# A change to a kernel

A Trainium2 kernel in raw Bass. Each change is traced through the code before it is run; then its result is given, and at the end why.

## The inputs

From the reference program:

~~~python
D_MODEL = 1024
BATCH = 1
SEQ = 256
DEPTH = 1
DEC_BATCH = 1
DEC_SEQ = 512
PAST_LEN = 128
GRID_W = 64
MIX_WIDTH = D_MODEL
NA_HEADS = 8
NA_HEAD_DIM = 64
NA_WIDTH = NA_HEADS * NA_HEAD_DIM
NA_ROWS = 8
NA_COLS = 16
RET_HEADS = 4
RET_HEAD_DIM = 128
RET_WIDTH = RET_HEADS * RET_HEAD_DIM
RET_CHUNK = 128
ROPE_BASE = 10000.0
IN_COLS = 3 * NA_WIDTH + 4 * RET_WIDTH
PEER_HEADS = 8
PEER_QDIM = 256
PEER_HALF = PEER_QDIM // 2
N_KEYS = 128
N_EXPERTS = N_KEYS * N_KEYS
PEER_TOPK = 16
PEER_BLOCK = 128
EPS = 1e-6
kernel_name = 'hymba_na_retnet_peer_encoder'
_drawn_inputs = setup_inputs
def setup_inputs(seed: int = 0) -> dict:
    key = jax.random.key(seed)
    ks = jax.random.split(key, 16)
    f32 = jnp.float32
    base = 1.0 - 2.0 ** (-5.0 - jnp.arange(RET_HEADS, dtype=f32))
    logit = jnp.log(base) - jnp.log1p(-base)
    return {
        'x_prompt': jax.random.normal(ks[0], (BATCH, SEQ, D_MODEL), f32),
        'x_sample': jax.random.normal(ks[1], (DEC_BATCH, DEC_SEQ, D_MODEL), f32),
        'norm1_g': 1.0 + 0.02 * jax.random.normal(ks[2], (DEPTH, D_MODEL), f32),
        'w_in': jax.random.normal(ks[3], (DEPTH, D_MODEL, IN_COLS), f32) * D_MODEL ** -0.5,
        'na_rpb': 0.1 * jax.random.normal(ks[4], (DEPTH, NA_HEADS, 2 * NA_ROWS - 1, 2 * NA_COLS - 1), f32),
        'ret_decay_fwd': logit[None, :] + 0.1 * jax.random.normal(ks[5], (DEPTH, RET_HEADS), f32),
        'ret_decay_bwd': logit[None, :] + 0.1 * jax.random.normal(ks[6], (DEPTH, RET_HEADS), f32),
        'ret_norm_g': 1.0 + 0.02 * jax.random.normal(ks[7], (DEPTH, RET_WIDTH), f32),
        'w_out': jax.random.normal(ks[8], (DEPTH, MIX_WIDTH, D_MODEL), f32) * MIX_WIDTH ** -0.5,
        'norm2_g': 1.0 + 0.02 * jax.random.normal(ks[9], (DEPTH, D_MODEL), f32),
        'peer_w_q': jax.random.normal(ks[10], (DEPTH, D_MODEL, PEER_HEADS * PEER_QDIM), f32) * D_MODEL ** -0.5,
        'peer_sub_keys': jax.random.normal(ks[11], (DEPTH, PEER_HEADS, 2, N_KEYS, PEER_HALF), f32) * PEER_HALF ** -0.5,
        'peer_u': jax.random.normal(ks[12], (DEPTH, N_EXPERTS, D_MODEL), f32) * D_MODEL ** -0.5,
        'peer_v': 0.5 * jax.random.normal(ks[13], (DEPTH, N_EXPERTS, D_MODEL), f32),
        'final_g': 1.0 + 0.02 * jax.random.normal(ks[14], (D_MODEL,), f32),
    }
def setup_inputs(seed=0):
    import zlib
    import numpy as np
    out = dict(_drawn_inputs(seed))
    spreads = {}
    factors = {}
    for name, (base, spread) in spreads.items():
        noise = np.random.default_rng([zlib.crc32(name.encode()), seed]).standard_normal(out[name].shape)
        drawn = base * np.exp(spread * noise) if base else spread * noise
        out[name] = __import__('jax').numpy.asarray(drawn.astype(out[name].dtype))
    for name, factor in factors.items():
        out[name] = (out[name] * factor).astype(out[name].dtype)
    return out
~~~

## The kernel

This version passes the check below. Parts that the changes do not touch are left out, as marked.

~~~python
import math
from contextlib import ExitStack
import concourse.bass as bass
import numpy as np
from concourse import mybir
F32 = mybir.dt.float32
F32R = mybir.dt.float32r
U32 = mybir.dt.uint32
ALU = mybir.AluOpType
ACT = mybir.ActivationFunctionType
AX = mybir.AxisListType
P = 128
D_MODEL = 1024
SEQ, DEC_SEQ = 256, 512
NT = (SEQ + DEC_SEQ) // P
TOK = NT * P
HALF = TOK // 2
TPH = NT // 2
KD = D_MODEL // P
# ... lines 20 to 23 left out
PEER_HEADS, TOPK, N_KEYS = 8, 16, 128
EPS = 1e-6
SEQS = [(0, SEQ // P), (SEQ // P, DEC_SEQ // P)]
C_NA_QK, C_NA_V, C_RET_QK, C_RET_V, C_RET_G, C_OUT, C_WQ, C_END = 0, 8, 12, 20, 24, 28, 36, 52
RING = 4
AHEAD = 3
# ... lines 30 to 36 stand in the diff
UNITS = NA_HEADS * NT
NEG = -1e30
def seq_of(tile):
    return 0 if tile < SEQS[1][0] else 1
# ... lines 41 to 48 left out
def encoder_program(nc, a):
    KB = 1024
    base0 = -(-nc.sbuf_base // 32) * 32
    ctx = ExitStack()
    with ctx:
# ... lines 54 to 57 left out
        def sem(name):
            return ctx.enter_context(nc.semaphore(name))
        ht_hi = sb("ht_hi", 0, [P, KD, TOK], F32R)
        ht_lo = sb("ht_lo", 24 * KB, [P, KD, TOK], F32R)
        at = 48 * KB
        small = {}
        for name, cols in (("ident", 128), ("iota", 128), ("g1", KD), ("g2", KD), ("dec_f", 4), ("dec_b", 4),
# ... lines 65 to 74 left out
        raw = sb("raw", A0 + 24 * KB, [P, RING, 1024])
        sp_hi = sb("sp_hi", A0 + 40 * KB, [P, RING, 1024], F32R)
# ... lines 77 to 91 left out
        rot_sin = sb("rot_sin", W0, [P, 2, HALF])
# ... lines 93 to 115 left out
        early_lo = sb("early_lo", A0 + 48 * KB, [P, 2, 1024], F32R)
        early_g = sb("early_g", W0 + 8 * KB, [P, 2, HALF])
# ... lines 118 to 126 left out
        chosen = sb("chosen", T0 + 4160, [P, 3, P])
        idx_t = sb("idx_t", T0 + 5888, [P, 3, 2, P])
        stage = sb("stage", A0 + 56 * KB, [P, N_KEYS, P])
        hot_a = sb("hot_a", A0 + 16 * KB, [P, HOT, 4, P])
        hot_b = sb("hot_b", T0 + 8960, [P, HOT, 4, P])
        v_hi = sb("v_hi", A0 + 40 * KB, [P, 4, 1024], F32R)
        u_hi = sb("u_hi", A0 + 56 * KB, [P, 4, 1024], F32R)
        u_lo = sb("u_lo", A0 + 72 * KB, [P, 4, 1024], F32R)
        fgain = sb("fgain", A0 + 88 * KB, [P, D_MODEL])
        junk2 = sb("junk2", A0 + 92 * KB, [P, D_MODEL])
        g_in = sb("g_in", W0, [P, 2, HALF])
        act_g = sb("act_g", W0 + 3 * KB, [P, 2, HALF])
        w_f = sb("w_f", W0 + 6 * KB, [P, 2, HALF])
        w_hi = sb("w_hi", W0 + 9 * KB, [P, 2, HALF], F32R)
        w_lo = sb("w_lo", W0 + 12 * KB, [P, 2, HALF], F32R)
        v_lo = sb("v_lo", W0 + 15 * KB, [P, 4, 1024], F32R)
        split = {"u": (u_hi, u_lo), "v": (v_hi, v_lo)}
        ps = ctx.enter_context(nc.psum_tensor("ps", [P, 8, 512], F32))
        S = {n: sem(n) for n in (
            "pool_const", "const_in", "x_in0", "x_in1", "mid_in", "late_in", "raw_in0", "raw_in1", "raw_in2", "raw_in3",
            "hi_ready", "lo_ready", "v_used", "ss_done", "ms_ready", "rms_ready", "src_ready", "tr_done",
            "hi_evac", "lo_evac", "t_done", "t_evac", "v_done", "v_evac", "band_in0", "band_in1", "band_ready",
            "na_scored", "na_max", "na_exp", "na_turned", "na_copied", "na_summed", "na_out",
            "rot_mm", "rot_c", "rot_s", "rot_done", "decay_arg", "decay_ready", "ret_qk_done", "ret_att",
# ... lines 151 to 157 stand in the diff
        x_in = [S["x_in0"], S["x_in1"]]
        band_in = [S["band_in0"], S["band_in1"]]
        park, x2_in = [S["park0"], S["park1"]], [S["x2_in0"], S["x2_in1"]]
# ... lines 161 to 166 stand in the diff
        def half_of(e):
            return e // 2 % 2
        def slot_of(e):
            return 2 * (e // 4 % 2) + e % 2
        def positive(n):
            return not isinstance(n, int) or n > 0
        def tile_cols(t):
            return slice(t * P, (t + 1) * P)
        def half_cols(m):
            return slice(m * HALF, (m + 1) * HALF)
# ... lines 177 to 197 left out
        def _(sp):
            for t in range(NT):
                sp.dma_start(mix[:, t, :], a["x"][t]).then_inc(x_in[t // TPH], 16)
            def load_chunk(c):
                if c >= RING:
                    sp.wait_ge(S["lo_ready"], c - RING + 1)
                sp.dma_start(raw[:, c % RING, :], a["front"][c]).then_inc(raw_in[c % RING], 16)
# ... lines 205 to 213 left out
            def load_u(row, par):
                sp.dma_start(raw[:, par, :], a["experts"][row, 0]).then_inc(u_in[par], 16)
            def load_v(row, par):
                sp.dma_start(raw[:, 2 + par, :], a["experts"][row, 1]).then_inc(v_in[par], 16)
            for par in range(2):
# ... lines 219 to 225 stand in the diff
            def load_x2(m):
                tiles = slice(m * TPH, m * TPH + TPH)
                sp.dma_start(x2[:, tiles, :], a["x2_park"][:, tiles, :]).then_inc(x2_in[m], 16)
            def load_scores(t):
                sp.dma_start(s_cur[:, :, :], a["scores"][t]).then_inc(S["s_in"], 16)
            sp.wait_ge(S["sc_done"], 4 * NT)
            load_scores(1)
            def store_gates(t, first, n, done):
# ... lines 234 to 264 stand in the diff
            def load_gates(i, e, par):
                sp.dma_start(g_in[:, par, :], a["gates"][row_of(i, e), :, half_cols(half_of(e))]
                             ).then_inc(gate_in[par], 16)
            def load_act(i, e, par):
                sp.dma_start(act_g[:, par, :], a["early"][row_of(i, e), half_of(e)]).then_inc(act_in[par], 16)
            for e in range(2):
                load_act(0, e, e)
            sp.wait_ge(S["g_first"], 16)
            sp.wait_ge(S["g_out"], 16 * GATE_STORES)
            for e in range(2):
                load_gates(0, e, e)
            for par in range(2):
                sp.wait_ge(S["v_lo"], par + 1)
                load_v(2 + par, par)
            load_x2(1)
            def step(i, e, early, end=False):
                r, par = e % 4 // 2, e % 2
                row = i * 4 + (2 * (e // 4) + 2 + r)
                if not (end and e >= 6):
                    sp.wait_ge(S["w_ready"], i * 8 + (e + 1))
                    load_gates(i, e + 2, par)
                    if early and not (end and e >= 6):
                        load_act(i, e + 2, par)
                if par == 0 and not early and not (end and e >= 0):
                    sp.wait_ge(S["u_lo"], row + 1)
                    load_u(row + 2, r)
                if par == 1 and not (end and not early):
                    sp.wait_ge(S["v_lo"], row + 1)
                    load_v(row + 2, r)
            for e in range(8):
                step(0, e, True)
                if e in (1, 3, 5):
                    store_gates(NT - 1, (e + 1) // 2 * PART, PART, S["g_first"])
            with sp.Fori(1, 3) as i:
                for e in range(8):
                    step(i, e, True)
            for par in range(2):
                sp.wait_ge(S["u_lo"], EARLY + par + 1)
                load_u(EARLY + 2 + par, par)
            sp.wait_ge(S["g_first"], 16 * STORES)
            with sp.Fori(3, EARLY_ITERS - 1) as i:
                for e in range(8):
                    step(i, e, True)
            for e in range(8):
                step(EARLY_ITERS - 1, e, early=e < 6)
            with sp.Fori(EARLY_ITERS, ITERS - 1) as i:
                for e in range(8):
                    step(i, e, False)
            for e in range(8):
                step(ITERS - 1, e, False, end=True)
# ... lines 315 to 319 left out
        def _(pool):
            steps = Steps(pool, S["pool_step"])
            steps.add(pool.memset(s["ident"][:, :], 0.0))
# ... lines 323 to 325 left out
            pool.affine_select(out=s["ident"][:, :], in_=s["ident"][:, :], compare_op=ALU.not_equal, fill=1.0,
# ... lines 327 to 347 left out
            for r in range(16):
                if r >= 2:
                    pool.wait_ge(S["rot_done"], r - 1)
                pool.tensor_tensor(rot_cos[:, r % 2], ret_qk[:, r // 2, half_cols(r % 2)],
                                   cos[:, half_cols(r % 2)], ALU.mult).then_inc(S["rot_c"], 1)
# ... lines 353 to 358 left out
            pool.dma_start(keys_t[:, :, :], a["keys"]).then_inc(S["keys_in"], 16)
            def decode(t):
                pool.wait_ge(S["tk_pos"], t + 1)
                keys = tif[:, t % 2].rearrange("p (h two) k -> p h two k", two=2)
                for k, one in enumerate((one1, one2)):
                    o4 = one[:, :, :].rearrange("p (h k) j -> p h k j", h=PEER_HEADS)
                    pool.tensor_tensor(o4, o4, keys[:, :, k, None, :].broadcast_to([P, PEER_HEADS, TOPK, TOPK]),
                                       ALU.mult).then_inc(S["one_ready"], 1)
# ... lines 367 to 399 stand in the diff
            def rows_lo(i, pair, early):
                for r in range(2):
                    row, slot = i * 4 + (2 * pair + 2 + r), 2 * (1 - pair) + r
                    if not early:
                        lo("u", row, r, slot)
                    lo("v", row, r, slot)
            for pair in range(2):
                rows_lo(0, pair, True)
            pool.wait_ge(S["g_first"], 16 * STORES)
            for r in range(2):
                lo("u", EARLY + r, r, r)
            pool.dma_start(fgain[:, :], a["fgain"].partition_broadcast(P)).then_inc(S["fg_in"], 16)
            with pool.Fori(1, EARLY_ITERS) as i:
                for pair in range(2):
                    rows_lo(i, pair, True)
            with pool.Fori(EARLY_ITERS, ITERS - 1) as i:
                for pair in range(2):
                    rows_lo(i, pair, False)
            rows_lo(ITERS - 1, 0, False)
        @block.scalar
        def _(act):
            def hi(c):
                act.wait_ge(raw_in[c % RING], 16 * (c // RING + 1))
                if c >= RING:
                    act.wait_ge(*used(c - RING))
                act.activation(sp_hi[:, c % RING], raw[:, c % RING], ACT.Copy).then_inc(S["hi_ready"], 1)
            def squares(n, m, ready):
# ... lines 427 to 434 left out
                cols = slice(NT * n + m * TPH, NT * n + m * TPH + TPH)
                act.activation(s["rms"][:, cols], s["ms"][:, cols], ACT.Sqrt).then_inc(S["rms_ready"], 1)
            def turned_hi(n, t, gain):
# ... lines 438 to 441 left out
                for k in range(KD):
                    src = ps[:, 2 + 2 * (tt % 2) + k // 4, tile_cols(k % 4)]
                    last = act.activation(ht_hi[:, k, tile_cols(t)], src, ACT.Copy, scale=gain[:, k:k + 1])
                last.then_inc(S["hi_evac"], 1)
            def heads_hi(t, k0, ready, n, done):
                act.wait_ge(ready, n)
                last = act.activation(ht_hi[:, k0:k0 + 4, tile_cols(t)],
                                      ps[:, t % 2, :].rearrange("p (k n) -> p k n", k=4), ACT.Copy)
                last.then_inc(done, 1)
            def t_out(c, m, dst):
                n = t_number(c, m)
                act.wait_ge(S["t_done"], n + 1)
                act.activation(dst[:, half_cols(m)], ps[:, n % 2, 0:HALF], ACT.Copy).then_inc(S["t_evac"], 1)
# ... lines 455 to 461 left out
            act.wait_ge(S["lg_arg"], 1)
            act.activation(s["lgt"][:, 8:16], s["lgt"][:, 16:24], ACT.Exp).then_inc(S["lg_exp"], 1)
# ... lines 464 to 469 left out
            for t in range(NT):
                act.wait_ge(S["v_done"], t + 1)
                act.activation(mix[:, t, WIDTH:], ps[:, 2 + t, :], ACT.Copy).then_inc(S["v_evac"], 1)
            for n in range(UNITS + 2):
# ... lines 474 to 480 left out
                if 1 <= n <= UNITS:
# ... lines 482 to 486 left out
                    act.activation(na_pt[:, u % 2, 0:L], ps[:, 4 + u % 2, 0:L], ACT.Copy
                                   ).then_inc(S["na_copied"], 1)
                c = C_RET_QK + n // 6
                if n < UNITS and n % 6 == 1:
                    hi(c + AHEAD)
# ... lines 492 to 495 left out
            for g in range(2):
                for c in range(C_RET_V + 4 * g, C_RET_G + 4 * g):
                    if c + AHEAD < C_OUT:
                        hi(c + AHEAD)
                for t in range(NT):
                    act.wait_ge(S["v_done"], NT * (g + 1) + t + 1)
                    if g == 0:
                        act.activation(ret_v[:, t], ps[:, 2 + t, :], ACT.Copy).then_inc(S["v_evac"], 1)
                    else:
                        act.activation(ret_gate[:, t], ps[:, 2 + t, :], ACT.Silu).then_inc(S["gate_silu"], 1)
            for c in range(C_OUT, C_OUT + AHEAD):
                hi(c)
# ... lines 508 to 511 left out
            for r, (h, q) in enumerate(ret_units):
# ... lines 513 to 518 left out
                act.activation(mix[:, t0:t0 + n, WIDTH + h * P:WIDTH + (h + 1) * P],
                               ps[:, 6 + r % 2, 0:n * P].rearrange("p (t e) -> p t e", t=n),
# ... lines 521 to 523 left out
            hi(C_OUT + AHEAD)
            for t in range(NT):
                heads_hi(t, 4, S["tr_done"], NT + t + 1, S["hi_evac"])
            for c in range(C_OUT + 1, C_WQ):
                hi(c + AHEAD)
# ... lines 529 to 532 left out
            for c, m in first_order(C_WQ) + [(c, m) for c in range(C_WQ + 2, C_END) for m in range(2)]:
                if ((c, m) in ((C_WQ, 0), (C_WQ + 1, 1)) or m == 0 and c >= C_WQ + 2) and c + AHEAD < C_END:
                    hi(c + AHEAD)
                t_out(c, m, q_t[:, c - C_WQ, :])
# ... lines 537 to 556 stand in the diff
            for t in range(NT):
                if t >= 3:
                    act.wait_ge(park[(t - 1) % 2], 16 * ((t - 1) // 2))
                for g in range(4):
# ... lines 561 to 594 stand in the diff
                    act.wait_ge(S["a_done"], i * 8 + (e + 1))
                    act.wait_ge(S["w_ready"], i * 8 + (e - 1))
                    act.activation(act_g[:, par], ps[:, 6 + par, 0:HALF], ACT.Gelu_apprx_tanh
                                   ).then_inc(S["gelu_done"], 1)
                act.wait_ge(S["w_ready"], i * 8 + (e + 1))
                if positive(i * 24 + 3 * (e - 1)):
                    act.wait_ge(S["y_done"], i * 24 + 3 * (e - 1))
                act.activation(w_hi[:, par], w_f[:, par], ACT.Copy).then_inc(S["w_hi_ready"], 1)
                if not (end and e >= 4):
                    n, slot = i * 32 + 16 * (e // 4 + 2), 2 * (1 - e // 4) + r
                    if par == 0 and not early:
                        hi("u", r, n, slot)
                    if par == 1:
                        hi("v", r, n, slot)
            for e in range(8):
                step(0, e, True)
            act.wait_ge(S["g_first"], 16 * STORES)
            for r in range(2):
                hi("u", r, 16 * (EARLY // 2 + 1), r)
            with act.Fori(1, EARLY_ITERS) as i:
                for e in range(8):
                    step(i, e, True)
            with act.Fori(EARLY_ITERS, ITERS - 1) as i:
                for e in range(8):
                    step(i, e, False)
            for e in range(8):
                step(ITERS - 1, e, False, end=True)
# ... lines 622 to 624 left out
        def _(pe):
            def exact(out, lhs, rhs, start, stop):
                for k, (l, r) in enumerate(((lhs[0], rhs[0]), (lhs[0], rhs[1]), (lhs[1], rhs[0]))):
                    last = pe.matmul(out, l, r, start=start and k == 0, stop=stop and k == 2,
                                     skip_group_check=True)
                return last
            def turn(n, t):
# ... lines 632 to 636 left out
                for k in range(KD):
                    last = pe.transpose(ps[:, bank + k // 4, tile_cols(k % 4)], h_tile[:, t % 2, tile_cols(k)],
                                        s["ident"][:, :])
# ... lines 640 to 738 left out
            def ret_scores(r):
                h, q = ret_units[r]
                t0, nt = SEQS[q]
                for k in range(nt):
# ... lines 743 to 745 left out
                    pe.matmul(ps[:, 2 + n % 4, 0:nt * P], ret_qk[:, 4 + h, tile_cols(t0 + k)],
# ... lines 747 to 749 left out
            for r, (h, q) in enumerate(ret_units):
                if r + 1 < len(ret_units):
                    ret_scores(r + 1)
                if r < NT:
                    if r >= 2:
                        pe.wait_ge(S["na_lo"], r - 1)
                    for k in range(4):
                        last = pe.transpose(ps[:, r % 2, tile_cols(k)], mix[:, r, tile_cols(k)],
                                            s["ident"][:, :])
# ... lines 759 to 764 left out
                for t in range(nt):
                    for k in range(nt):
                        last = pe.matmul(ps[:, 6 + r % 2, tile_cols(t)], att[:, r % 2, k, tile_cols(t)],
                                         ret_v[:, t0 + k, h * P:(h + 1) * P], start=k == 0, stop=k == nt - 1,
                                         skip_group_check=True)
# ... lines 770 to 775 left out
            for t in range(NT):
# ... lines 777 to 779 left out
                for k in range(4):
                    last = pe.transpose(ps[:, t % 2, tile_cols(k)], mix[:, t, (4 + k) * P:(5 + k) * P],
                                        s["ident"][:, :])
# ... lines 783 to 786 left out
                    pe.wait_ge(S["v_evac"], 3 * NT)
                v_chunk(c)
            first_chunks(2, C_WQ)
            for c in range(C_WQ + 2, C_END):
# ... lines 791 to 857 stand in the diff
                pe.wait_ge(S["u_lo"], row_of(i, e) + 1)
                pe.wait_ge(S["gelu_done"], i * 8 + (e - 1))
                for k in range(KD):
                    w = slice(k * P, (k + 1) * P)
                    last = exact(ps[:, 6 + par, 0:HALF], (u_hi[:, slot, w], u_lo[:, slot, w]),
                                 (ht_hi[:, k, half_cols(half_of(e))], ht_lo[:, k, half_cols(half_of(e))]),
                                 k == 0, k == KD - 1)
                last.then_inc(S["a_done"], 1)
            def add_experts(i, e):
# ... lines 867 to 869 left out
                for t in range(TPH):
                    w = (w_hi[:, par, tile_cols(t)], w_lo[:, par, tile_cols(t)])
                    if par == 0 and positive(i * 12 + (3 * (e // 2) - 2 + t)):
                        pe.wait_ge(S["y_added"], i * 12 + (3 * (e // 2) - 2 + t))
                    for c in range(2):
                        cols = slice(c * 512, c * 512 + 512)
# ... lines 876 to 882 stand in the diff
                for e in range(8):
                    add_experts(i, e)
            scores(EARLY_ITERS, 0)
            with pe.Fori(EARLY_ITERS, ITERS - 1) as i:
# ... lines 887 to 894 left out
        def _(dve):
            steps = Steps(dve, S["dve_step"])
            def lo(c):
                dve.wait_ge(S["hi_ready"], c + 1)
                dve.tensor_tensor(sp_lo[:, c % RING], raw[:, c % RING], sp_hi[:, c % RING].bitcast(F32),
                                  ALU.subtract).then_inc(S["lo_ready"], 1)
            def rstd(n, m):
                cols = slice(NT * n + m * TPH, NT * n + m * TPH + TPH)
# ... lines 903 to 915 left out
            def turned_lo(n, t, gain):
# ... lines 917 to 919 left out
                for k in range(KD):
                    src = ps[:, bank + k // 4, (k % 4) * P:(k % 4 + 1) * P]
                    hi_part = ht_hi[:, k, tile_cols(t)].bitcast(F32)
                    dst = ht_lo[:, k, tile_cols(t)]
                    last = dve.scalar_tensor_tensor(dst, src, gain[:, k:k + 1], hi_part, ALU.mult, ALU.subtract)
                last.then_inc(S["lo_evac"], 1)
            def heads_lo(t, k0, ready, n, done):
                dve.wait_ge(ready, n)
                dve.tensor_tensor(ht_lo[:, k0:k0 + 4, tile_cols(t)],
                                  ps[:, t % 2, :].rearrange("p (k n) -> p k n", k=4),
                                  ht_hi[:, k0:k0 + 4, tile_cols(t)].bitcast(F32), ALU.subtract).then_inc(done, 1)
            def log_decays():
# ... lines 932 to 934 left out
                for k, src in enumerate((s["dec_f"], s["dec_b"])):
# ... lines 936 to 942 left out
                dve.tensor_copy(z, y).then_inc(S["lg_arg"], 1)
                dve.wait_ge(S["lg_exp"], 1)
# ... lines 945 to 981 left out
            for n in range(UNITS + 2):
                if n < UNITS:
# ... lines 984 to 986 left out
                    row = (6 - 2 * (t - SEQS[q][0]))
# ... lines 988 to 1049 left out
            for r, (h, q) in enumerate(ret_units):
# ... lines 1051 to 1059 left out
                for t in range(nt):
                    last = dve.bn_stats(stats[:, (t0 + t) * RET_HEADS + h, :], ps[:, 6 + r % 2, tile_cols(t)])
# ... lines 1062 to 1073 left out
            for t in range(NT):
                for h in range(RET_HEADS):
                    o = mix[:, t, WIDTH + h * P:WIDTH + (h + 1) * P]
                    k = t * RET_HEADS + h
                    last = dve.tensor_scalar(o, o, mv[:, k, 0:1], ret_rs[:, k:k + 1], ALU.subtract, ALU.mult)
# ... lines 1079 to 1086 left out
            for half in range(2):
                for c in range(C_OUT + 4 * half + (half == 0), C_OUT + 4 * half + 4):
                    lo(c + AHEAD)
                cols = slice(half * 512, half * 512 + 512)
                for t in range(NT):
                    dve.wait_ge(S["v_done"], NT * (3 + half) + t + 1)
                    dve.tensor_tensor(x2[:, t, cols], ps[:, 2 + t, :], x_again[:, t, cols], ALU.add
# ... lines 1094 to 1104 left out
                lo(c + AHEAD)
            def best_keys(t):
                sl = t % 2
                if t:
# ... lines 1109 to 1115 stand in the diff
                        last = dve.max(tv[:, sl, ks[k], 0:8], sc[k])
                    steps.add(last)
                    steps.settle()
                    for k in range(4):
# ... lines 1120 to 1130 left out
            def best_pairs(t):
# ... lines 1132 to 1156 left out
                last.then_inc(S["tk_second"], 1)
                dve.wait_ge(S["tk_second"], t + 1)
                dve.tensor_tensor(gexp[:, sl], bv[:, :, :], bv[:, :, 0:1].broadcast_to([P, PEER_HEADS, TOPK]),
                                  ALU.subtract).then_inc(S["tk_diff"], 1)
# ... lines 1161 to 1167 left out
            def hot_ranks(t):
                steps.settle()
                if t:
                    dve.wait_ge(S["tk_chosen"], t)
# ... lines 1172 to 1175 left out
            def choices(t):
                sl = t % 2
                dve.wait_ge(S["tk_exp"], t + 1)
                if t:
                    dve.wait_ge(S["idx_turned"], t)
# ... lines 1181 to 1189 left out
                last.then_inc(S["tk_chosen"], 1)
            def turned_choice(t):
                dve.wait_ge(S["idx_turned"], t + 1)
                dve.tensor_copy(idx_t[:, :, t % 2, :], ps[:, 6, 0:3 * P].rearrange("p (c n) -> p c n", c=3)
                                ).then_inc(S["idx_ready"], 1)
            def hot(t, i, k, first=False):
                if not first:
                    dve.wait_ge(S["gate_mm"], i * HOT + (32 * t + k - (HOT - 1)))
# ... lines 1198 to 1203 left out
            for t in range(NT + 1):
# ... lines 1205 to 1217 left out
                if t:
                    dve.wait_ge(S["idx_ready"], t)
# ... lines 1220 to 1234 left out
            def step(i, e, early):
# ... lines 1236 to 1238 left out
                else:
                    dve.wait_ge(S["gelu_done"], i * 8 + (e + 1))
# ... lines 1241 to 1260 left out
            dve.wait_ge(S["fg_in"], 16)
# ... lines 1262 to 1301 left out
    par = np.arange(2)[:, None, None, None]
# ... lines 1303 to 1313 left out
def kernel(**inputs):
# ... lines 1315 to 1318 left out
    for name, v in laid_out(**{k: np.asarray(x) for k, x in inputs.items()}).items():
        arrays[f"in_{name}"] = v
        aps[name] = nc.dram_tensor(f"in_{name}", v.shape, mybir.dt.from_np(v.dtype), kind="ExternalInput").ap()
    aps["gates"] = nc.dram_tensor("gates", (N_KEYS, N_KEYS, TOK), F32, kind="Internal").ap()
    aps["early"] = nc.dram_tensor("early", (EARLY, 2, P, HALF), F32, kind="Internal").ap()
    aps["scores"] = nc.dram_tensor("scores", (NT, P, 16, N_KEYS), F32, kind="Internal").ap()
    aps["x2_park"] = nc.dram_tensor("x2_park", (P, NT, D_MODEL), F32, kind="Internal").ap()
    aps["y"] = nc.dram_tensor("out_y", (NT, P, D_MODEL), F32, kind="ExternalOutput").ap()
# ... lines 1327 to 1330 left out
~~~

## The check

Each version is built for the chip and then run in the instruction-level simulator with its race detector on. The run must end, and the outputs must be finite and agree with the reference within bounds. A version can fail by a data race, a semaphore race, a deadlock, NaN or inf, wrong values, a read of memory that it has not written, or a refusal by the build. The simulator fills memory that was never written with NaN and refuses most reads of bytes that still belong to an earlier tile. The race detector takes semaphore waits and drains, with what follows from them, as order. Queue order serves between TensorE's matmuls and transposes, except in the row-tile case below; on another engine it does not order a compute instruction's write after an earlier compute instruction's read, whatever the distance. It also counts as data races, when nothing orders them, two engines on one PSUM bank and 32-partition quadrant, reads included; two matmuls from different row tiles of one tiling mode into one bank and quadrant; and two Pool instructions in which different Q7 cores both read or both write the same 16 partitions, the cores being counted from each operand's start partition. A wait on an engine's compute instruction covers its earlier compute instructions. Most reads of SBUF or PSUM bytes last written under another tensor's name are refused, padding included.

## Change 1, to the kernel above

~~~diff
--- before.py
+++ after.py
@@ -30,7 +30,8 @@
 BAND_ROWS = 14
 DIFF = 896
 EARLY_ROWS = [6] * NT + [4]
-EARLY = sum(EARLY_ROWS)
+IN_GATES = 2
+EARLY = sum(EARLY_ROWS) + IN_GATES * NT
 STORES = 4
 GATE_STORES = STORES * (NT - 2) + 3
 HOT = 4
@@ -151,7 +152,7 @@
             "ret_o", "na_tr", "na_hi", "na_lo", "ret_stat", "ret_copied", "ret_var", "ret_sd", "gate_silu", "gate_ready", "xa_in",
             "dve_step", "pool_step", "sc_done", "tk_first", "tk_second", "tk_diff", "tk_exp", "tk_pos",
             "one_ready", "tk_chosen", "idx_turned", "idx_ready", "x2_out", "hot_ready", "hot_gated",
-            "gate_mm", "gate_evac", "g_out", "g_first", "x2_in0", "x2_in1", "s_evac", "park0", "park1", "s_in", "keys_in", "fg_in", "lg_arg", "pool_pass", "lg_exp",
+            "gate_mm", "g_out", "g_first", "x2_in0", "x2_in1", "evac", "park0", "park1", "s_in", "keys_in", "fg_in", "lg_arg", "pool_pass", "lg_exp",
             "u_in0", "u_in1", "v_in0", "v_in1", "g_in0", "g_in1", "act_in0", "act_in1", "early_out0", "early_out1", "u_hi", "u_lo", "v_hi", "v_lo",
             "a_done", "gelu_done", "w_ready", "w_hi_ready", "w_lo_ready", "y_done", "y_added", "y_out")}
         raw_in = [S[f"raw_in{i}"] for i in range(RING)]
@@ -161,6 +162,8 @@
         u_in, v_in = [S["u_in0"], S["u_in1"]], [S["v_in0"], S["v_in1"]]
         gate_in = [S["g_in0"], S["g_in1"]]
         act_in, early_out = [S["act_in0"], S["act_in1"]], [S["early_out0"], S["early_out1"]]
+        def gate_evacs(n):
+            return n + 4 * NT
         ITERS, EARLY_ITERS = N_KEYS // 4, EARLY // 4
         def row_of(i, e):
             return i * 4 + (2 * (e // 4) + e % 2)
@@ -219,7 +222,7 @@
                 sp.wait_ge(S["lo_ready"], C_END - RING + par + 1)
                 load_u(par, par)
             for t in range(1, NT):
-                sp.wait_ge(S["s_evac"], 4 * t + 4)
+                sp.wait_ge(S["evac"], 4 * t + 4)
                 sp.dma_start(a["scores"][t], sc_out[:, (t - 1) % 2]).then_inc(park[(t - 1) % 2], 16)
             for k in range(2):
                 sp.wait_ge(park[k], 16 * ((NT - k) // 2))
@@ -234,31 +237,37 @@
                 sp.dma_start(a["gates"][bass.ds(first, n), :, tile_cols(t)].rearrange("i j t -> j i t"),
                              stage[:, bass.ds(first, n)]).then_inc(done, 16)
             PART = N_KEYS // STORES
-            row = 0
+            def early(i):
+                for par in range(2):
+                    sp.wait_ge(S["u_lo"], i * 2 + (par + 1))
+                    load_u(i * 2 + (par + 2), par)
+                    for m in range(2):
+                        sp.wait_ge(S["gelu_done"], i * 4 + (2 * par + m + 1))
+                        sp.dma_start(a["early"][i * 2 + par, m], early_g[:, m]).then_inc(early_out[m], 16)
+            pair = 0
             for t, rows in enumerate(EARLY_ROWS):
                 if t >= 2:
-                    sp.wait_ge(S["gate_evac"], 32 * (t - 1))
+                    sp.wait_ge(S["evac"], gate_evacs(32 * (t - 1)))
                     first = N_KEYS - rows // 2 * PART
                     store_gates(t - 2, 0, first, S["g_out"])
-                with sp.Fori(row // 2, (row + rows) // 2) as i:
+                with sp.Fori(pair, pair + rows // 2) as i:
                     if t >= 2:
-                        store_gates(t - 2, i * PART + (first - row // 2 * PART), PART, S["g_out"])
-                    for par in range(2):
-                        sp.wait_ge(S["u_lo"], i * 2 + (par + 1))
-                        load_u(i * 2 + (par + 2), par)
-                        for m in range(2):
-                            sp.wait_ge(S["gelu_done"], i * 4 + (2 * par + m + 1))
-                            sp.dma_start(a["early"][i * 2 + par, m], early_g[:, m]).then_inc(early_out[m], 16)
-                row += rows
+                        store_gates(t - 2, i * PART + (first - pair * PART), PART, S["g_out"])
+                    early(i)
+                pair += rows // 2
                 if 1 <= t and t + 1 < NT:
                     sp.wait_ge(S["tk_first"], 4 * t + 4)
                     load_scores(t + 1)
-            sp.wait_ge(S["tk_second"], NT)
-            for par in range(2):
-                load_v(par, par)
-            sp.wait_ge(S["tk_chosen"], NT)
-            load_x2(0)
-            sp.wait_ge(S["gate_evac"], 32 * NT)
+                if t == NT:
+                    sp.wait_ge(S["tk_second"], NT)
+                    for par in range(2):
+                        load_v(par, par)
+                    sp.wait_ge(S["tk_chosen"], NT)
+                    load_x2(0)
+                if t:
+                    early(pair)
+                    pair += 1
+            sp.wait_ge(S["evac"], gate_evacs(32 * NT))
             store_gates(NT - 1, 0, PART, S["g_first"])
             for m in range(2):
                 sp.wait_ge(early_out[m], 16 * EARLY)
@@ -367,33 +376,38 @@
             def hold(ready, n):
                 pool.wait_ge(ready, n)
                 pool.sem_inc(S["pool_pass"], 1)
-            def early(k0, k1):
-                with pool.Fori(k0 // 2, k1 // 2) as i:
-                    for par in range(2):
-                        hold(S["u_hi"], i * 2 + (par + 1))
-                        pool.tensor_tensor(early_lo[:, par], raw[:, par], sp_hi[:, par].bitcast(F32), ALU.subtract
-                                           ).then_inc(S["u_lo"], 1)
+            def early(i):
+                for par in range(2):
+                    hold(S["u_hi"], i * 2 + (par + 1))
+                    pool.tensor_tensor(early_lo[:, par], raw[:, par], sp_hi[:, par].bitcast(F32), ALU.subtract
+                                       ).then_inc(S["u_lo"], 1)
             def lo(which, row, par, slot):
                 hold(S[which + "_hi"], row + 1)
                 hi_part, lo_part = split[which]
                 pool.tensor_tensor(lo_part[:, slot], raw[:, par if which == "u" else 2 + par],
                                    hi_part[:, slot].bitcast(F32), ALU.subtract).then_inc(S[which + "_lo"], 1)
-            def gated(t):
-                with pool.Fori(0, P // (4 * HOT)) as i:
+            def gated(t, i0, i1):
+                with pool.Fori(i0, i1) as i:
                     for k in range(HOT):
                         hold(S["hot_ready"], i * HOT + (32 * t + k + 1))
                         pool.tensor_tensor(hot_a[:, k], hot_a[:, k],
                                            idx_t[:, 2, t % 2, bass.ds(i * (4 * HOT) + 4 * k, 4), None
                                                  ].broadcast_to([P, 4, P]), ALU.mult).then_inc(S["hot_gated"], 1)
-            row = 0
+            early(0)
+            pair = 1
             for t, rows in enumerate(EARLY_ROWS):
-                early(row, row + 2)
+                early(pair)
                 if t:
                     decode(t - 1)
-                early(row + 2, row + rows)
-                row += rows
+                with pool.Fori(pair + 1, pair + rows // 2) as i:
+                    early(i)
+                pair += rows // 2
                 if t:
-                    gated(t - 1)
+                    gated(t - 1, 0, 6)
+                    if t < NT:
+                        early(pair)
+                        pair += 1
+                    gated(t - 1, 6, 8)
             for r in range(2):
                 lo("v", r, r, r)
             pool.wait_ge(S["gate_mm"], 32 * NT)
@@ -537,20 +551,22 @@
             def early_hi(row, par, n):
                 act.wait_ge(u_in[par], n)
                 act.activation(sp_hi[:, par], raw[:, par], ACT.Copy).then_inc(S["u_hi"], 1)
-            def early_row(i, par, first, last):
-                for m in range(2):
-                    act.wait_ge(S["a_done"], i * 4 + (2 * par + m + 1))
-                    if not (first and par == 0):
-                        act.wait_ge(early_out[m], i * 32 + 16 * par)
-                    act.activation(early_g[:, m], ps[:, m, 0:HALF], ACT.Gelu_apprx_tanh
-                                   ).then_inc(S["gelu_done"], 1)
-                if not last:
+            def early_gelu(i, par, m):
+                act.wait_ge(S["a_done"], i * 4 + (2 * par + m + 1))
+                if positive(i * 32 + 16 * par):
+                    act.wait_ge(early_out[m], i * 32 + 16 * par)
+                act.activation(early_g[:, m], ps[:, m, 0:HALF], ACT.Gelu_apprx_tanh
+                               ).then_inc(S["gelu_done"], 1)
+            def early_pair(i):
+                for par in range(2):
+                    for m in range(2):
+                        early_gelu(i, par, m)
                     early_hi(i * 2 + (par + 2), par, i * 16 + 32)
             def gates_out(t, i, k):
                 act.wait_ge(S["gate_mm"], i * HOT + (32 * t + k + 1))
                 act.activation(stage[:, :, bass.ds(i * (4 * HOT) + 4 * k, 4)],
                                ps[:, 2 + k, :].rearrange("p (t i) -> p i t", t=4), ACT.Copy
-                               ).then_inc(S["gate_evac"], 1)
+                               ).then_inc(S["evac"], 1)
             for par in range(2):
                 early_hi(par, par, 16)
             act.wait_ge(S["x2_out"], 16)
@@ -561,34 +577,35 @@
                     act.wait_ge(S["sc_done"], 4 * t + g + 1)
                     act.activation(sc_out[:, (t - 1) % 2 if t else 2, 4 * g:4 * g + 4, :],
                                    ps[:, 2 + g, :].rearrange("p (k n) -> p k n", k=4), ACT.Copy
-                                   ).then_inc(S["s_evac"], 1)
+                                   ).then_inc(S["evac"], 1)
             def hi(which, par, n, slot):
                 act.wait_ge((u_in if which == "u" else v_in)[par], n)
                 act.activation(split[which][0][:, slot], raw[:, par if which == "u" else 2 + par], ACT.Copy
                                ).then_inc(S[which + "_hi"], 1)
-            row = 0
+            early_pair(0)
+            pair = 1
             for t, rows in enumerate(EARLY_ROWS):
-                if t == 0:
-                    for par in range(2):
-                        early_row(0, par, True, False)
-                with act.Fori(row // 2 + (t == 0), (row + rows) // 2 - (t == NT)) as i:
-                    for par in range(2):
-                        early_row(i, par, False, False)
-                row += rows
-                if t == NT:
-                    for par in range(2):
-                        early_row(EARLY // 2 - 1, par, False, True)
-                    for r in range(2):
-                        hi("v", r, 16, r)
-                else:
+                end = sum(EARLY_ROWS[:t + 1]) // 2 + max(t - 1, 0)
+                with act.Fori(pair, end) as i:
+                    early_pair(i)
+                pair = end
+                if t < NT:
                     act.wait_ge(S["tk_diff"], t + 1)
                     act.activation(gexp[:, t % 2], gexp[:, t % 2], ACT.Exp).then_inc(S["tk_exp"], 1)
                 if t >= 2:
                     act.wait_ge(S["g_out"], 16 * (STORES * (t - 1) if t < NT else GATE_STORES))
                 if t:
-                    with act.Fori(0, P // (4 * HOT)) as i:
-                        for k in range(HOT):
-                            gates_out(t - 1, i, k)
+                    for par in range(2):
+                        for m in range(2):
+                            with act.Fori(4 * par + 2 * m, 4 * par + 2 * m + 2) as i:
+                                for k in range(HOT):
+                                    gates_out(t - 1, i, k)
+                            early_gelu(pair, par, m)
+                        if t < NT:
+                            early_hi(pair * 2 + par + 2, par, pair * 16 + 32)
+                    pair += 1
+            for r in range(2):
+                hi("v", r, 16, r)
             def step(i, e, early, end=False):
                 r, par = e % 4 // 2, e % 2
                 if not early:
@@ -791,67 +808,62 @@
                 for m in range(2):
                     for part in range(3):
                         t_part(c, m, part)
-            def turn_choice(t):
-                pe.wait_ge(S["tk_chosen"], t + 1)
-                if t:
-                    pe.wait_ge(S["idx_ready"], t)
-                for k in range(3):
-                    last = pe.transpose(ps[:, 6, tile_cols(k)], chosen[:, k, :], s["ident"][:, :])
-                last.then_inc(S["idx_turned"], 1)
             def key_scores(t):
                 for g in range(4):
                     if t:
-                        pe.wait_ge(S["s_evac"], 4 * t + g - 3)
+                        pe.wait_ge(S["evac"], 4 * t + g - 3)
                     for k in range(4):
                         last = pe.matmul(ps[:, 2 + g, tile_cols(k)], q_t[:, 4 * g + k, tile_cols(t)],
                                          keys_t[:, 4 * g + k, :], start=True, stop=True, skip_group_check=True)
                     last.then_inc(S["sc_done"], 1)
-            def early(k0, k1):
-                with pe.Fori(k0 // 2, k1 // 2) as i:
-                    for par in range(2):
-                        pe.wait_ge(S["u_lo"], i * 2 + (par + 1))
-                        for m in range(2):
-                            if not (k0 == 0 and par == 0):
-                                pe.wait_ge(S["gelu_done"], i * 4 + (2 * par + m - 1))
-                            for k in range(KD):
-                                w = slice(k * P, (k + 1) * P)
-                                last = exact(ps[:, m, 0:HALF], (sp_hi[:, par, w], early_lo[:, par, w]),
-                                             (ht_hi[:, k, half_cols(m)], ht_lo[:, k, half_cols(m)]),
-                                             k == 0, k == KD - 1)
-                            last.then_inc(S["a_done"], 1)
-            def gates(t):
-                if t == 0:
-                    some_gates(0, 0, 1, True)
-                some_gates(t, t == 0, P // (4 * HOT), False)
-            def some_gates(t, i0, i1, first):
-                with pe.Fori(int(i0), i1) as i:
-                    for k in range(HOT):
-                        pe.wait_ge(S["hot_gated"], i * HOT + (32 * t + k + 1))
-                        if not first:
-                            pe.wait_ge(S["gate_evac"], i * HOT + (32 * t + k - 3))
-                        for q in range(4):
-                            last = pe.matmul(ps[:, 2 + k, tile_cols(q)], hot_b[:, k, q, :], hot_a[:, k, q, :],
-                                             start=True, stop=True, skip_group_check=True)
-                        last.then_inc(S["gate_mm"], 1)
+            def early_part(i, par, m, k0, k1):
+                if k0 == 0:
+                    pe.wait_ge(S["u_lo"], i * 2 + (par + 1))
+                    if positive(i * 4 + (2 * par + m - 1)):
+                        pe.wait_ge(S["gelu_done"], i * 4 + (2 * par + m - 1))
+                for k in range(k0, k1):
+                    w = slice(k * P, (k + 1) * P)
+                    last = exact(ps[:, m, 0:HALF], (sp_hi[:, par, w], early_lo[:, par, w]),
+                                 (ht_hi[:, k, half_cols(m)], ht_lo[:, k, half_cols(m)]), k == 0, k == KD - 1)
+                if k1 == KD:
+                    last.then_inc(S["a_done"], 1)
+            def early_pair(i):
+                for par in range(2):
+                    for m in range(2):
+                        early_part(i, par, m, 0, KD)
+            def gates(t, pair):
+                for g in range(32):
+                    k = g % HOT
+                    pe.wait_ge(S["hot_gated"], t * 32 + (g + 1))
+                    pe.wait_ge(S["evac"], t * 32 + gate_evacs(g - 3))
+                    for q in range(4):
+                        last = pe.matmul(ps[:, 2 + k, tile_cols(q)], hot_b[:, k, q, :], hot_a[:, k, q, :],
+                                         start=True, stop=True, skip_group_check=True)
+                    last.then_inc(S["gate_mm"], 1)
+                    early_part(pair, g // 16, g // 8 % 2, g % 8, g % 8 + 1)
+            def turn_choice(t):
+                pe.wait_ge(S["tk_chosen"], t + 1)
+                for k in range(3):
+                    last = pe.transpose(ps[:, 6, tile_cols(k)], chosen[:, k, :], s["ident"][:, :])
+                last.then_inc(S["idx_turned"], 1)
+            def period(t, pairs):
+                pair = t * 4 - 1
+                early_pair(pair)
+                early_pair(pair + 1)
+                turn_choice(t - 1)
+                if pairs == 3:
+                    early_pair(pair + 2)
+                gates(t - 1, pair + pairs)
             pe.wait_ge(S["t_evac"], 64)
             pe.wait_ge(S["keys_in"], 16)
             for t in range(NT):
                 key_scores(t)
-            early(0, 2)
-            row = 2
-            for t, rows in enumerate(EARLY_ROWS):
-                if t == 0:
-                    rows -= 2
-                if t == 0:
-                    early(row, row + rows)
-                    pe.wait_ge(S["s_evac"], 4 * NT)
-                else:
-                    early(row, row + 4)
-                    turn_choice(t - 1)
-                    if rows > 4:
-                        early(row + 4, row + rows)
-                    gates(t - 1)
-                row += rows
+            early_pair(0)
+            with pe.Fori(1, 3) as i:
+                early_pair(i)
+            with pe.Fori(1, NT) as t:
+                period(t, 3)
+            period(NT, 2)
             pe.wait_ge(S["gelu_done"], 2 * EARLY)
             def scores(i, e):
                 par, slot = e % 2, slot_of(e)
@@ -876,7 +888,7 @@
                         last = exact(ps[:, 2 * t + c, :], w, (v_hi[:, slot, cols], v_lo[:, slot, cols]),
                                      par == 0, par == 1)
                     last.then_inc(S["y_done"], 1)
-            pe.wait_ge(S["gate_evac"], 32 * NT)
+            pe.wait_ge(S["evac"], gate_evacs(32 * NT))
             for e in range(8):
                 add_experts(0, e)
             with pe.Fori(1, EARLY_ITERS) as i:
@@ -1109,7 +1121,7 @@
                     dve.wait_ge(S["s_in"], 16 * t)
                 for g in range(4):
                     if t == 0:
-                        dve.wait_ge(S["s_evac"], g + 1)
+                        dve.wait_ge(S["evac"], g + 1)
                     ks = [4 * g + k for k in range(4)]
                     sc = [(s_cur if t else sc_out[:, 2])[:, k, :] for k in ks]
                     for k in range(4):
~~~

### Trace

1. Hunks in order.
 - `EARLY` gains `IN_GATES * NT`.
 - `s_evac` and `gate_evac` merge into `evac`, and `gate_evacs(n)` adds 4*NT.
 - SP: the score stores wait on `evac`. The early loop becomes `early(i)` per pair, with one extra pair after each tile t >= 1. `load_v` and `load_x2(0)` move ahead of the last pair.
 - Pool: `early(i)` per pair runs one pair ahead, and `gated` is split 0..6 and 6..8 with `early(pair)` between (`early_lo`, `hot_a`, `u_lo`, `hot_gated`).
 - ACT: `early_gelu` and `early_pair`; the gate evacuations (banks 2..5 into `stage`) are interleaved with four `early_gelu` (banks 0, 1) and two `early_hi`.
 - PE: `early_part`, and `gates(t, pair)` with one k-slice of an early matmul after each gate group. `turn_choice` loses its `idx_ready` wait. `period` runs in a Fori.
 - The later PE wait and the DVE wait are renamed to `evac`.

2. Constants. `EARLY_ROWS` is [6]*6+[4], sum 40; plus 2*6 gives 52. `EARLY_ITERS` is 13 and there are 26 pairs. 52 divides by 4, and the DRAM tensor `early` is sized by `EARLY`, so the row indices 0..51 fit.

3. Do all four engines walk the same 26 pairs?
 - SP: t=0 takes 0..2; t=1 takes 3..5, then 6; t=2 takes 7..9, then 10; t=6 takes 23, 24, then 25.
 - PE: pairs 0, 1, 2; period t has pair = 4t-1, so t=1 takes 3, 4, 5 with gates on 6; t=6 takes 23, 24 with gates on 25.
 - ACT: pair 0; t=0 end=3, so 1, 2; t=1 end=6, so 3..5, then 6; t=2 end=9+1=10, so 7..9, then 10; t=6 end=20+5=25, so 23, 24, then 25.
 - Pool: 0; t=0 takes 1, 2, 3; t=1 takes 4, 5, 6, and 7 inside the gated split; t=6 takes 24, 25.
 The counts agree at 26 pairs each.

4. `evac` counts. ACT issues 24 score evacuations first, then the gates. PE gate g=0 of tile 0 waits for 0+24-3=21. Increment 21 is tile 5, group 0, which read bank 2, the bank being rewritten. g=3 waits for 24, bank 5. g=4 waits for 25, the first gate evacuation, bank 2. SP at t=2 waits for 32+24=56, all of tile 0's gates. DVE's `g + 1` and SP's `4 * t + 4` lie inside the first 24. One engine raises the semaphore in order, so no other increment can stand in.

5. Is bank 6 safe without `pe.wait_ge(S["idx_ready"], t)`? `turn_choice(1)` follows `gates(0)` on PE, and `gates(0)` waited on `hot_gated`. Pool raised that after `hot_ready`. The printed DVE code waits `idx_ready` t before the hot work for that tile, though the surrounding lines are partly left out. The earlier DVE read of bank 6 therefore precedes the new transpose by way of `hot_ready` and `hot_gated`.

6. Buffers of the early pairs. Pool overwrites `early_lo[:, par]` after `u_hi` for the new row. ACT issues that `early_hi` only after the `a_done` waits for both halves of the old row, so PE has finished reading `sp_hi` and `early_lo`. SP reloads `raw[:, par]` after `u_lo`. `early_g[:, m]` is guarded by `early_out[m]`: pair 1, par 0 needs 32, which is two stores. Bank m is guarded by `gelu_done` i*4+2par+m-1: pair 0, par 1, m 0 waits for 1. Nothing is left unordered here.

7. Does the new interleave order its own waits without a cycle? The first gate period is t=1, pair 6.
 - `u_hi` count on entry: 2 initial rows, then `early_pair(0)`..`early_pair(5)` add 12, giving 14.
 - Pool has done `early(4)`, decode(0), `early(5)`, `early(6)`; `early(6)` needs at most 14. Then `gated(0, 0, 6)` raises `hot_gated` to at most 24, then comes `early(7)`, then `gated(0, 6, 8)`.
 - `early(7)`: `hold(S["u_hi"], i * 2 + (par + 1))` gives 15 for par 0 and 16 for par 1.
 - ACT, par 0: `act.Fori(0, 2)` gates, gelu(6,0,0), `Fori(2, 4)`, gelu(6,0,1), then `early_hi(14, 0, ...)`, which makes `u_hi` 15. That needs gates up to 16 and passes.
 - ACT, par 1: `Fori(4, 6)`, gelu(6,1,0), then `Fori(6, 8)`, gelu(6,1,1), and only then `early_hi(15, 1, ...)`, which would make `u_hi` 16.

8. Following that last stretch:
 - ACT at i=6, k=0 executes `act.wait_ge(S["gate_mm"], i * HOT + (32 * t + k + 1))`, value 25.
 - PE raises the 25th `gate_mm` at g=24, after `pe.wait_ge(S["hot_gated"], t * 32 + (g + 1))`, value 25.
 - Pool raises `hot_gated` 25 at i=6, k=0, inside `gated(t - 1, 6, 8)`, which stands after `early(7)`.
 - Pool is held in `early(7)`, par 1, by `u_hi` >= 16, which ACT raises only past its own wait for `gate_mm` 25.
 The ring is Pool(`u_hi` 16) -> ACT(`gate_mm` 25) -> PE(`hot_gated` 25) -> Pool.

9. Can anything open the ring? `u_hi` is raised only by `early_hi` and by `hi("u", ...)`, both on ACT and later in its stream than the blocked wait. `gate_mm` is raised only in PE's `gates`, and `hot_gated` only in Pool's `gated`. The Trainium skill says the ScalarE and GpSimd queues are strict FIFO, so nothing later on those engines passes the blocked instruction. The value 24 from `gated(0, 0, 6)` falls one short of g=24. The split at 6 would suit an `early_hi` issued before gates i=6, 7, which holds for par 0 and not for par 1.

10. Other places up to that point. SP in `early(6)` needs `u_lo` 13 and 14 (raised by Pool's `early(6)`) and the loads of rows 14 and 15, so the input for `early_hi(15, 1)` is available and does not alter the ring. SP then stops on `gelu_done` 28, which is behind the ring. DVE's hot steps depend on `gate_mm` and stop as well. The remaining hunks, the `hi("u")` count 16*27 and `gate_evacs(32 * NT)`, are consistent but not reached.

11. Weighing. The counts, bank guards and buffer guards traced up to period 1 close. The cycle in the first gate period does not depend on timing: every schedule reaches Pool on `u_hi` 16, ACT on `gate_mm` 25 and PE on `hot_gated` 25. No race was found before it, so the expected first failure is a hang.

Verdict before the run: it deadlocks (chance of passing: 3 in 100).

### Result

The version deadlocked.

~~~text
DeadlockException: Deadlock detected!
simulate(): machine quiescent with 5 timeline(s) still parked — deadlock:
  Core 0: ACT waits for PE, PE waits for PL, PL waits for ACT.
  The program has branches, so an instruction said to be still to come may never run.
  Core 0: ACT is stuck at I-14936 (FusedRegOps, just before kernel.py:567): gate_mm (Sem168) is 24 and must be >= 25. PE I-9380 (Matmult, kernel.py:840) adds 1 on each pass of its loop, and PE is stuck in that loop at I-9697; 63 more instructions would add to it.
  Core 0: PE is stuck at I-9697 (RegisterAlu, just before kernel.py:840): hot_gated (Sem167) is 24 and must be >= 25. PL I-1655 (TensorTensor, kernel.py:393) would add 1, but comes 7 instructions after I-1642, where PL is stuck; 43 more instructions would add to it.
  Core 0: PL is stuck at I-1642 (EventSemaphore, just before kernel.py:382): u_hi (Sem192) is 15 and must be >= 16. ACT I-3695 (Activation, kernel.py:553) would add 1, but comes 15 instructions after I-14936, where ACT is stuck; 26 more instructions would add to it.
  Core 0: SP is stuck at I-406 (DMACopy, kernel.py:246): gelu_done (Sem197) is 27 and must be >= 28. ACT I-3693 (Activation, kernel.py:558) would add 1, but comes 14 instructions after I-14936, where ACT is stuck; 56 more instructions would add to it.
  Core 0: DVE is stuck at I-15073 (FusedRegOps, just before kernel.py:1211): gate_mm (Sem168) is 24 and must be >= 25. PE I-9380 (Matmult, kernel.py:840) adds 1 on each pass of its loop, and PE is stuck in that loop at I-9697; 63 more instructions would add to it.
~~~

## Trying a fix

Steps 7 and 8 found this fault. In the message PL needs `u_hi` 16 (it is 15), ACT needs `gate_mm` 25 and PE needs `hot_gated` 25 (both 24). The par 1 half of Pool's `early(pair)` must follow `gated(t - 1, 6, 8)`; par 0 may stay where it is.

~~~diff
--- before.py
+++ after.py
@@ -377,6 +377,6 @@
                 pool.wait_ge(ready, n)
                 pool.sem_inc(S["pool_pass"], 1)
-            def early(i):
-                for par in range(2):
+            def early(i, pars=(0, 1)):
+                for par in pars:
                     hold(S["u_hi"], i * 2 + (par + 1))
                     pool.tensor_tensor(early_lo[:, par], raw[:, par], sp_hi[:, par].bitcast(F32), ALU.subtract
@@ -406,7 +406,9 @@
                     gated(t - 1, 0, 6)
                     if t < NT:
-                        early(pair)
+                        early(pair, (0,))
+                    gated(t - 1, 6, 8)
+                    if t < NT:
+                        early(pair, (1,))
                         pair += 1
-                    gated(t - 1, 6, 8)
             for r in range(2):
                 lo("v", r, r, r)
~~~

Pool now raises `hot_gated` to 32 before it waits for `u_hi` 16, so PE and ACT can finish the gate period. PE needs `u_lo` 16 only in `early_pair(7)`, after `gates(0, 6)`. The total of 52 early rows and their order stay the same. The remaining risk is a fault in periods 2 to 6 or in the later phase that the hang hid, for instance one that rests on DVE lines left out or on the earlier `load_x2(0)`. Chance of passing: 85 in 100.

The patched version passed the check.

The run confirms the patch under the check, periods 2 to 6 and the later phase included; the patched version was not run on a chip. The patch cures the fault: Pool changes its order and gains no wait. It gives up only the par 1 subtraction between gate groups; par 0 keeps its place. The last period, t = `NT`, runs no early pair there, so the printed code shows no other place to mend.

## Why change 1 failed

The deciding rule is that a wait cannot be met while its only increment lies behind another engine's wait that needs it in turn. It comes from the code and the message. Before the change, Pool's early rows and ACT's `early_hi` calls of a period all stood ahead of that period's gates, so no `u_hi` that Pool awaited ahead of a period's gates depended on those gates.

The Trainium skill's page "PSUM — Partial Sum Buffer" gives ScalarE and GpSimd strict FIFO queues, so a chip would be expected to hang too (inferred, not run).

The trace in hindsight. The trace's verdict was right; steps 7 and 8 decided it. Step 9's remark that the split at 6 suits par 0 and not par 1 is the line along which the patched version divides the work. Step 10's `gelu_done` 28 is 6*4+2+1+1, for pair 6, par 1, m 1.

Step 5 rested on DVE lines partly left out, and the first run stopped before a second `turn_choice`. The patched version leaves the removed `idx_ready` wait out and passes, which settles that doubt for the check. The buffer guards of step 6 are likewise unchanged in it.

To carry over. When a producer loop is split and other work with its own wait is put between the parts, list for each half of that work which increment it needs, and check that the engine raising it does not first need, directly or through a third engine, output from the part now standing behind.
